# A change to a kernel

A Trainium2 kernel in Tile for eight cores. Each change is traced through the code before it is run; then its result is given, and at the end why.

## The inputs

From the reference program:

~~~python
D_MODEL = 1024
BATCH = 1
SEQ = 1024
DEPTH = 1
MIX_WIDTH = D_MODEL
POOL_CH = D_MODEL // 4
POOL_GROUPS = 4
POOL_GROUP_DIM = POOL_CH // POOL_GROUPS
POOL_WINDOWS = (2, 4, 8, 16)
CONV_CH = D_MODEL // 4
DW_CONV_LEN = 31
MEM_TOKENS = 256
MEM_HEADS = 4
MEM_CH = D_MODEL // 2
MEM_HEAD_DIM = MEM_CH // MEM_HEADS
IN_PROJ_WIDTH = POOL_CH + 2 * CONV_CH + MEM_CH
N_EXPERTS = 64
TOP_K = 8
EXPERT_DIM = D_MODEL // 4
SHARED_DIM = D_MODEL // 4
ROUTED_SCALE = 2.5
MOE_BLOCK = 128
LN_EPS = 1e-5
DEEPNORM_ALPHA = float((2 * DEPTH) ** 0.25)
DEEPNORM_BETA = float((8 * DEPTH) ** -0.25)
kernel_name = "hymba_pool_conformer_memattn_moe_deepnorm"
_drawn_inputs = setup_float32
def setup_float32(seed: int = 0) -> dict:
    key = jax.random.key(0)
    ks = jax.random.split(key, 26)
    f32 = jnp.float32
    nrm = lambda k, shape, scale: jax.random.normal(k, shape, f32) * scale
    L = DEPTH
    return {
        "x": nrm(ks[0], (BATCH, SEQ, D_MODEL), 1.0),
        "mem": nrm(ks[1], (BATCH, MEM_TOKENS, D_MODEL), 1.0),
        "w_in": nrm(ks[2], (L, D_MODEL, IN_PROJ_WIDTH), D_MODEL ** -0.5),
        "w_pool": nrm(ks[3], (L, POOL_GROUPS, POOL_GROUP_DIM, POOL_GROUP_DIM), POOL_GROUP_DIM ** -0.5),
        "pool_scale": 1.0 + nrm(ks[4], (L, POOL_CH), 0.02),
        "w_dw": nrm(ks[5], (L, DW_CONV_LEN, CONV_CH), DW_CONV_LEN ** -0.5),
        "b_dw": nrm(ks[6], (L, CONV_CH), 0.02),
        "conv_norm_g": 1.0 + nrm(ks[7], (L, CONV_CH), 0.02),
        "conv_norm_b": nrm(ks[8], (L, CONV_CH), 0.02),
        "w_kv": nrm(ks[9], (L, D_MODEL, 2 * MEM_CH), D_MODEL ** -0.5),
        "w_out": nrm(ks[10], (L, MIX_WIDTH, D_MODEL), MIX_WIDTH ** -0.5 * DEEPNORM_BETA),
        "ln1_g": 1.0 + nrm(ks[11], (L, D_MODEL), 0.02),
        "ln1_b": nrm(ks[12], (L, D_MODEL), 0.02),
        "w_router": nrm(ks[13], (L, D_MODEL, N_EXPERTS), D_MODEL ** -0.5),
        "router_bias": nrm(ks[14], (L, N_EXPERTS), 0.01),
        "w_gate": nrm(ks[15], (L, N_EXPERTS, D_MODEL, EXPERT_DIM), D_MODEL ** -0.5),
        "w_up": nrm(ks[16], (L, N_EXPERTS, D_MODEL, EXPERT_DIM), D_MODEL ** -0.5),
        "w_down": nrm(ks[17], (L, N_EXPERTS, EXPERT_DIM, D_MODEL), EXPERT_DIM ** -0.5 * DEEPNORM_BETA),
        "w_gate_sh": nrm(ks[18], (L, D_MODEL, SHARED_DIM), D_MODEL ** -0.5),
        "w_up_sh": nrm(ks[19], (L, D_MODEL, SHARED_DIM), D_MODEL ** -0.5),
        "w_down_sh": nrm(ks[20], (L, SHARED_DIM, D_MODEL), SHARED_DIM ** -0.5 * DEEPNORM_BETA),
        "ln2_g": 1.0 + nrm(ks[21], (L, D_MODEL), 0.02),
        "ln2_b": nrm(ks[22], (L, D_MODEL), 0.02),
        "mem_norm_g": 1.0 + nrm(ks[23], (D_MODEL,), 0.02),
        "mem_norm_b": nrm(ks[24], (D_MODEL,), 0.02),
    }
def setup_float32(seed=0):
    import zlib
    import numpy as np
    out = dict(_drawn_inputs(seed))
    spreads = {}
    factors = {'pool_scale': 10.256,
     'b_dw': 3.132,
     'conv_norm_g': 12.042,
     'conv_norm_b': 11.91,
     'ln2_g': 20.662,
     'ln2_b': 21.341,
     'mem_norm_g': 8.0,
     'mem_norm_b': 10.68}
    for name, (base, spread) in spreads.items():
        noise = np.random.default_rng([zlib.crc32(name.encode()), seed]).standard_normal(out[name].shape)
        drawn = base * np.exp(spread * noise) if base else spread * noise
        out[name] = __import__('jax').numpy.asarray(drawn.astype(out[name].dtype))
    for name, factor in factors.items():
        out[name] = (out[name] * factor).astype(out[name].dtype)
    return out
def setup_inputs():
    return {k: jnp.asarray(v).astype(jnp.bfloat16) for k, v in setup_float32(0).items()}
~~~

## The kernel

This version passes the check below. Parts that the changes do not touch are left out, as marked.

~~~python
import numpy as np
import ml_dtypes
import concourse.bass as bass
from concourse import mybir
F32 = mybir.dt.float32
F16 = mybir.dt.float16
BF = mybir.dt.bfloat16
U32 = mybir.dt.uint32
I32 = mybir.dt.int32
ALU = mybir.AluOpType
ACTF = mybir.ActivationFunctionType
AX = mybir.AxisListType
ALL8 = ("core_a", "core_b", "hbm")
# ... lines 14 to 31 stand in the diff
        t0 = 128 * c
        for g, w in enumerate((2, 4, 8, 16)):
            lo = w // 2
            hi = w - 1 - lo
            for t in range(128):
                a, b = max(t0 + t - lo, 0), min(t0 + t + hi + 1, 1024)
                for s in range(a, b):
# ... lines 39 to 42 left out
                    elif r < 0:
                        p16[c, r + 16, 512 + g * 128 + t] = v
                    else:
                        p16[c, r - 128 + 16, 512 + g * 128 + t] = v
        for j in range(8):
            p16[c, 8 * c + j, 1024 + j] = 1.0
        p32[c, 0:16, 0] = 0.0 if c == 0 else 1.0
# ... lines 50 to 55 stand in the diff
    return c16, p16, p32, cbf
def kernel(tc, ins, outs):
    nc = tc.nc
    x, mem = ins["x"], ins["mem"]
    out = outs[0]
    V, S, G, T, SP = nc.vector, nc.scalar, nc.gpsimd, nc.tensor, nc.sync
# ... lines 62 to 66 left out
    pid = SP.partition_id()
    from contextlib import ExitStack
    with ExitStack() as es:
        dram = es.enter_context(tc.tile_pool(name="dram", bufs=1, space=bass.MemoryType.DRAM))
        cp = es.enter_context(tc.sbuf_pool(name="cp", bufs=1))
        wp = es.enter_context(tc.sbuf_pool(name="wp", bufs=1))
        pt = es.enter_context(tc.psum_pool(name="pt", bufs=2))
        pm = es.enter_context(tc.psum_pool(name="pm", bufs=3))
        pa = es.enter_context(tc.psum_pool(name="pa", bufs=3))
        def PT(shape, dt=F16):
            return pt.tile(shape, dt, name="t", tag="t")
        def PM(shape, dt=F32):
            return pm.tile(shape, dt, name="m", tag="m")
# ... lines 80 to 102 stand in the diff
        V.memset(pw[:], -0.5)
# ... lines 104 to 115 stand in the diff
            cng = ap.tile([128, 256], BF, name="cng")
            cnb = ap.tile([128, 256], BF, name="cnb")
            wpl = ap.tile([128, 2, 128], BF, name="wpl")
            ln1g = ap.tile([128, 1024], BF, name="ln1g")
            ln1b = ap.tile([128, 1024], BF, name="ln1b")
            wr = ap.tile([128, 8, 64], BF, name="wr")
            rb = ap.tile([128, 64], BF, name="rb")
            V.memset(vecs[:], 0.0)
            V.memset(wpl[:], 0.0)
            SP.dma_start(out=cbf[:], in_=cbfd[:, :])
            SP.dma_start(out=mem_sb[:], in_=mem[0].rearrange("(t p) d -> p t d", p=128))
            SP.dma_start(out=vecs[0:8, :], in_=ins["mem_norm_g"][:].rearrange("(k p) -> k p", p=128))
            SP.dma_start(out=vecs[8:16, :], in_=ins["mem_norm_b"][:].rearrange("(k p) -> k p", p=128))
            SP.dma_start(out=vecs[16:18, :], in_=ins["pool_scale"][0].rearrange("(k p) -> k p", p=128))
            SP.dma_start(out=wkv[:], in_=ins["w_kv"][0].rearrange("(k p) c -> p k c", p=128))
            SP.dma_start(out=wdw[:], in_=ins["w_dw"][0])
            SP.dma_start(out=x_sb[:], in_=x[0, bass.ds(pid * 128, 128), :])
            SP.dma_start(out=xh[0:16, :], in_=x[0, bass.ds((pid * 128 + 1008) % 1024, 16), :])
            SP.dma_start(out=xh[16:32, :], in_=x[0, bass.ds((pid * 128 + 128) % 1024, 16), :])
            SP.dma_start(out=p32[:], in_=p32d[bass.ds(pid, 1), :, :].rearrange("o p f -> p (o f)"))
            SP.dma_start(out=c16[:], in_=c16d[:, :])
            win_v = ins["w_in"][0].rearrange("(k p) c -> p k c", p=128)
            SP.dma_start(out=win[:, :, 256:768], in_=win_v[:, :, 256:768])
            SP.dma_start(out=win[:, :, 0:256], in_=win_v[:, :, 0:256])
            SP.dma_start(out=win[:, :, 768:1280], in_=win_v[:, :, 768:1280])
            SP.dma_start(out=p16[:], in_=p16d[bass.ds(pid, 1), :, :].rearrange("o p f -> p (o f)"))
            SP.dma_start(out=bdw[:], in_=ins["b_dw"][0:1, :])
            for g in range(4):
                r0 = 64 * (g % 2)
                SP.dma_start(out=wpl[r0:r0 + 64, g // 2, r0:r0 + 64], in_=ins["w_pool"][0, g])
            SP.dma_start(out=cng[:], in_=ins["conv_norm_g"][0:1, :].to_broadcast([128, 256]))
            SP.dma_start(out=cnb[:], in_=ins["conv_norm_b"][0:1, :].to_broadcast([128, 256]))
            SP.dma_start(out=wout[:], in_=ins["w_out"][0].rearrange("(k p) c -> p k c", p=128))
            SP.dma_start(out=ln1g[:], in_=ins["ln1_g"][0:1, :].to_broadcast([128, 1024]))
            SP.dma_start(out=ln1b[:], in_=ins["ln1_b"][0:1, :].to_broadcast([128, 1024]))
            SP.dma_start(out=wr[:], in_=ins["w_router"][0].rearrange("(k p) c -> p k c", p=128))
            SP.dma_start(out=rb[:], in_=ins["router_bias"][0:1, :].to_broadcast([128, 64]))
# ... lines 153 to 160 stand in the diff
            def load_expert(ev, wgt, wdt):
# ... lines 162 to 177 stand in the diff
                    for t in range(2):
                        T.transpose(ps[:, k, 128 * t:128 * t + 128],
# ... lines 180 to 188 stand in the diff
            st = PM([128, 512])
            for k in range(8):
                T.matmul(st[:, 0:256], onesbf, memT[:, k, :], start=(k == 0), stop=(k == 7))
            for k in range(8):
                T.matmul(st[:, 256:512], onesbf, sq[:, k, :], start=(k == 0), stop=(k == 7))
            cb = PM([128, 2])
            for k in range(8):
                T.matmul(cb[:, 0:1], gwh[:, k, :], onesbf[:, 0:1], start=(k == 0), stop=False)
            for k in range(8):
                T.matmul(cb[:, 0:1], gwl[:, k, :], onesbf[:, 0:1], start=False, stop=(k == 7))
            for k in range(8):
                T.matmul(cb[:, 1:2], wkv[:, k, :], vT[:, 8 + k:9 + k], start=(k == 0), stop=(k == 7))
            kvp = PM([128, 256])
            for k in range(8):
# ... lines 203 to 230 stand in the diff
            ps = PT([128, 8, 128], BF)
            for k in range(8):
                T.transpose(ps[:, k, :], x_sb[:, k * 128:(k + 1) * 128], ibf)
            V.tensor_copy(xT[:, :, 16:144], ps[:])
            ps = PT([128, 8, 32], BF)
            for k in range(8):
                T.transpose(ps[:, k, :], xh[:, k * 128:(k + 1) * 128], ibf[0:32, 0:32])
            V.tensor_copy(xT[:, :, 0:16], ps[:, :, 0:16])
            V.tensor_copy(xT[:, :, 144:160], ps[:, :, 16:32])
            S.copy(xhT[:], ps[:])
            wps = PT([128, 2, 32], BF)
            for ct in range(2):
# ... lines 243 to 249 stand in the diff
            glu = ap.tile([128, 2, 160], F16, name="glu")
            for ct in range(2):
                va = PM([128, 160])
                vg = PM([128, 160])
                for k in range(8):
                    T.matmul(vg[:], win[:, k, 512 + ct * 128:640 + ct * 128], xT[:, k, :], start=(k == 0), stop=(k == 7))
                for k in range(8):
                    T.matmul(va[:], win[:, k, 256 + ct * 128:384 + ct * 128], xT[:, k, :], start=(k == 0), stop=(k == 7))
                th = ap.tile([128, 160], F32, name="th", tag="th", bufs=2)
                S.activation(th[:], vg[:], ACTF.Tanh, scale=0.5)
                V.scalar_tensor_tensor(glu[:, ct, :], th[:], 1.0, va[:], ALU.add, ALU.mult)
            cv = PA([128, 256])
            for ct in range(2):
                o = cv[:, ct * 128:(ct + 1) * 128]
                T.matmul(o, onesbf[0:1, :], bdw[:, ct * 128:(ct + 1) * 128], start=True, stop=False)
                for k in range(31):
                    T.matmul(o, glu[:, ct, k + 1:k + 129], diag[:, ct, k, :], start=False, stop=(k == 30))
            mxT = ap.tile([128, 8, 128], F16, name="mxT")
            def ln_stats(src_list, name):
                st6 = ap.tile([128, len(src_list), 6], F32, name="st6" + name)
                mv = ap.tile([128, 4], F32, name="mv" + name)
                for i, s_ in enumerate(src_list):
                    V.bn_stats(st6[:, i, :], s_)
                V.bn_aggr(mv[:, 0:2], st6[:].rearrange("p a b -> p (a b)"))
                V.tensor_scalar(mv[:, 2:3], mv[:, 1:2], EPS, None, ALU.add)
# ... lines 275 to 284 stand in the diff
            ps = PT([128, 2, 128])
            for ct in range(2):
                T.transpose(ps[:, ct, :], yc[:, ct * 128:(ct + 1) * 128], ident)
            V.tensor_scalar(mxT[:, 2:4, :], ps[:], 0.5, None, ALU.mult)
            uo = ap.tile([128, 256], F16, name="uo")
            uh = ap.tile([32, 256], F16, name="uh")
            up = PM([128, 256])
            for k in range(8):
                T.matmul(up[:], xT[:, k, 16:144], win[:, k, 0:256], start=(k == 0), stop=(k == 7))
            S.copy(uo[:], up[:])
            up2 = PM([32, 256])
            for k in range(8):
                T.matmul(up2[:], xhT[:, k, :], win[:, k, 0:256], start=(k == 0), stop=(k == 7))
            S.copy(uh[:], up2[:])
            dps = PM([128, 4, 128])
# ... lines 300 to 303 left out
            dT = ap.tile([128, 2, 128], F16, name="dT")
            for g in range(4):
                r0 = 64 * (g % 2)
                S.copy(dT[r0:r0 + 64, g // 2, :], dps[r0:r0 + 64, g, :])
            yp = PM([128, 2, 128])
            for c in range(2):
                T.matmul(yp[:, c, :], wpl[:, c, :], dT[:, c, :], start=True, stop=True)
            for c in range(2):
                V.tensor_scalar(mxT[:, c, :], yp[:, c, :], vT[:, 16 + c:17 + c], None, ALU.mult)
            qps = PM([128, 4, 128])
            for h in range(4):
                for k in range(8):
                    T.matmul(qps[:, h, :], win[:, k, 768 + h * 128:896 + h * 128], xT[:, k, 16:144], start=(k == 0), stop=(k == 7))
            qh = ap.tile([128, 4, 128], F16, name="qh")
# ... lines 318 to 324 stand in the diff
                    T.transpose(ps[:, 2 * h + t, :], kvg[:, 4 + h, 128 * t:128 * t + 128], ident)
            V.tensor_copy(vsb[:], ps[:].rearrange("p (h t) d -> p h t d", h=4))
            sc_ = 128.0 ** -0.5
# ... lines 328 to 336 stand in the diff
                    h = 2 * hp + hh
                    o = sp_[:, hh, :]
                    T.matmul(o, qh[:, h, :], kvg[:, h, 0:256], start=True, stop=False)
                    T.matmul(o, qh[:, h, :], kvg[:, h, 256:512], start=False, stop=False)
                    T.matmul(o, ql[:, h, :], kvg[:, h, 0:256], start=False, stop=True)
                V.tensor_reduce(nm[:, 2 * hp:2 * hp + 2], sp_[:], AX.X, ALU.max)
                V.tensor_scalar(nm[:, 2 * hp:2 * hp + 2], nm[:, 2 * hp:2 * hp + 2], -sc_, None, ALU.mult)
                for hh in range(2):
                    h = 2 * hp + hh
                    S.activation(pe[:, h, :], sp_[:, hh, :], ACTF.Exp, bias=nm[:, h:h + 1], scale=sc_, accum_out=den[:, h:h + 1])
                V.reciprocal(rden[:, 2 * hp:2 * hp + 2], den[:, 2 * hp:2 * hp + 2])
                for hh in range(2):
                    h = 2 * hp + hh
                    V.tensor_scalar(pn[:, h, :], pe[:, h, :], rden[:, h:h + 1], None, ALU.mult)
                ps = PT([128, 4, 128])
                for hh in range(2):
                    for t in range(2):
                        T.transpose(ps[:, 2 * hh + t, :], pn[:, 2 * hp + hh, 128 * t:128 * t + 128], ident)
                V.tensor_copy(pTs[:, 2 * hp:2 * hp + 2], ps[:].rearrange("p (h t) d -> p h t d", h=2))
            ops = PM([128, 4, 128])
            for h in range(4):
# ... lines 358 to 364 stand in the diff
                    T.matmul(mp[:], mxT[:, c, :], wout[:, c, n * 512:(n + 1) * 512], start=(c == 0), stop=(c == 7))
                V.scalar_tensor_tensor(r1[:, n * 512:(n + 1) * 512], x_sb[:, n * 512:(n + 1) * 512], ALPHA, mp[:], ALU.mult, ALU.add)
# ... lines 367 to 419 stand in the diff
            P1 = bp.tile([64, 1024], F16, name="P1")
# ... lines 421 to 519 stand in the diff
                inc = cc.remote_dma_broadcast_einops(rec[:], part[0:1024, :], remote_sem=cc.sems[0], rearrange="R (S p) f -> S p R f")
                cc.wait_inc(cc.sems[0], inc, acquire=[rec[:]])
            r2 = fp.tile([128, 1024], F32, name="r2")
            for n in range(2):
                f = PA([128, 512])
# ... lines 525 to 528 left out
                V.scalar_tensor_tensor(r2[:, n * 512:(n + 1) * 512], x1[:, n * 512:(n + 1) * 512], ALPHA, f[:], ALU.mult, ALU.add)
# ... lines 530 to 534 left out
            V.tensor_scalar(mv[:, 2:3], mv[:, 1:2], EPS, None, ALU.add)
            rstd_of(mv[:, 3:4], mv[:, 2:3], 1)
# ... lines 537 to 540 left out
            with tc.collective(replica_groups=GROUPS, shared_outs=[oall[:]], sems=1) as cc:
                inc = cc.remote_dma_broadcast_einops(oall[:], ob[:], remote_sem=cc.sems[0], repeat="R p f -> S p R f")
                cc.wait_inc(cc.sems[0], inc, acquire=[oall[:]])
            SP.dma_start(out=out[0].rearrange("(r p) f -> p r f", p=128), in_=oall[:])
~~~

## The check

Each version is built for the chip and then run in the instruction-level simulator with its race detector on. The run must end, and the outputs must be finite and agree with the reference within bounds. A version can fail by a data race, a semaphore race, a deadlock, NaN or inf, wrong values, a read of memory that it has not written, or a refusal by the build. The simulator fills memory that was never written with NaN and refuses most reads of bytes that still belong to an earlier tile. Tile gives a tile its slot at its first write; tiles of one tag take their slots in the order in which the code first writes them, while other ready work may be reordered; a deadlock over slots is found when the kernel is built.

## Change 1, to the kernel above

~~~diff
--- before.py
+++ after.py
@@ -14,18 +14,22 @@
 GROUPS = [list(range(8))]
 ALPHA = float(2 ** 0.25)
 EPS = 1e-5
-NPOS = 16
+CAP = 192
+HC = 96
+NX = 6
+NP = 8 + NX
 def input_shard_spec():
     return {"w_kv": (None, None, ALL8)}
 def _consts():
-    c16 = np.zeros((128, 512), np.float16)
+    c16 = np.zeros((128, 544), np.float16)
     c16[:, 0:128] = np.eye(128)
-    c16[:, 128:256] = np.arange(128)[None, :] + 1
-    c16[:, 256:384] = 128.0
-    c16[0:64, 384:448] = np.triu(np.ones((64, 64)), 1)
-    c16[0:64, 448] = np.arange(64)
-    c16[:, 456:464] = np.arange(8)[None, :] * 128 + np.arange(128)[:, None] + 1
-    c16[:, 464:465] = 1.0
+    c16[:, 128:320] = np.arange(CAP)[None, :] + 1
+    c16[:, 320:448] = CAP
+    c16[0:64, 448:512] = np.triu(np.ones((64, 64)), 1)
+    c16[0:64, 512] = np.arange(64)
+    c16[:, 513] = 1.0
+    c16[:, 520:528] = np.arange(8)[None, :] * 128 + np.arange(128)[:, None] + 1
+    c16[:, 528:533] = (np.arange(5)[None, :] + 1) * CAP
     p16 = np.zeros((8, 128, 1032), np.float16)
     p32 = np.zeros((8, 128, 16), np.float32)
     for c in range(8):
@@ -50,6 +54,7 @@
         p32[c, 16:32, 0] = 0.0 if c == 7 else 1.0
         p32[c, :, 1:9] = 8 * np.arange(8)[None, :] + c
         p32[c, :, 9] = 1024 + np.arange(128) + 1
+        p32[c, :, 10] = 1024 + HC + np.arange(128) + 1
     cbf = np.zeros((128, 256), ml_dtypes.bfloat16)
     cbf[:, 0:128] = np.eye(128)
     cbf[:, 128:256] = 1.0
@@ -80,23 +85,23 @@
         def PA(shape, dt=F32):
             return pa.tile(shape, dt, name="a", tag="a")
         xall = dram.tile([1024, 1024], F16, name="xall")
-        part = dram.tile([1152, 1024], BF, name="part")
-        c16 = cp.tile([128, 512], F16, name="c16")
+        part = dram.tile([1216, 1024], BF, name="part")
+        c16 = cp.tile([128, 544], F16, name="c16")
         cbf = cp.tile([128, 256], BF, name="cbf")
         p16 = cp.tile([128, 1032], F16, name="p16")
         p32 = cp.tile([128, 16], F32, name="p32")
         x1 = cp.tile([128, 1024], F16, name="x1")
         zero = cp.tile([128, 1024], BF, name="zero")
-        pw = cp.tile([128, 256], F32, name="pw")
-        wg_e = wp.tile([128, 4, 8, 512], BF, name="wg_e")
-        wd_e = wp.tile([128, 4, 2, 1024], BF, name="wd_e")
+        pw = cp.tile([128, 4], F32, name="pw")
+        wg_e = wp.tile([128, 6, 8, 512], BF, name="wg_e")
+        wd_e = wp.tile([128, 6, 2, 1024], BF, name="wd_e")
         wg_s = wp.tile([128, 8, 512], BF, name="wg_s")
         wd_s = wp.tile([128, 2, 1024], BF, name="wd_s")
         hTs = cp.tile([128, 2, 128], F16, name="hTs")
         ln2g = cp.tile([128, 1024], BF, name="ln2g")
         ln2b = cp.tile([128, 1024], BF, name="ln2b")
         ident = c16[:, 0:128]
-        iota1 = c16[:, 128:256]
+        iota1 = c16[:, 128:320]
         ibf = cbf[:, 0:128]
         onesbf = cbf[:, 128:256]
         V.memset(zero[:], 0.0)
@@ -104,12 +109,18 @@
         def rstd_of(dst, var_ap, n):
             G.tensor_tensor(dst, var_ap, pw[:, 0:n], ALU.pow)
         with tc.sbuf_pool(name="ap", bufs=1) as ap:
-            mem_sb = ap.tile([128, 2, 1024], BF, name="mem_sb")
-            wkv = ap.tile([128, 8, 128], BF, name="wkv")
+            win = ap.tile([128, 8, 1280], BF, name="win")
+            diag = ap.tile([128, 2, 31, 128], BF, name="diag")
             vecs = ap.tile([32, 128], BF, name="vecs")
+            vT = ap.tile([128, 32], BF, name="vT")
+            kvg = ap.tile([128, 8, 512], F16, name="kvg")
+            kvs = ap.tile([128, 512], F16, name="kvs")
+            mstk = ExitStack()
+            m1 = mstk.enter_context(tc.sbuf_pool(name="m1", bufs=1))
+            mem_sb = m1.tile([128, 2, 1024], BF, name="mem_sb")
+            wkv = m1.tile([128, 8, 128], BF, name="wkv")
             x_sb = ap.tile([128, 1024], BF, name="x_sb")
             xh = ap.tile([32, 1024], BF, name="xh")
-            win = ap.tile([128, 8, 1280], BF, name="win")
             wout = ap.tile([128, 8, 1024], BF, name="wout")
             wdw = ap.tile([31, 256], BF, name="wdw")
             bdw = ap.tile([1, 256], BF, name="bdw")
@@ -153,8 +164,6 @@
             SP.dma_start(out=wg_s[:, :, 0:256], in_=ins["w_gate_sh"][0].rearrange("(k p) c -> p k c", p=128))
             SP.dma_start(out=wg_s[:, :, 256:512], in_=ins["w_up_sh"][0].rearrange("(k p) c -> p k c", p=128))
             SP.dma_start(out=wd_s[:], in_=ins["w_down_sh"][0].rearrange("(k p) c -> p k c", p=128))
-            for i in range(9):
-                SP.dma_start(out=part[128 * i:128 * (i + 1), :], in_=zero[:])
             wgd = ins["w_gate"][0].rearrange("e (k p) c -> p e k c", p=128)
             wud = ins["w_up"][0].rearrange("e (k p) c -> p e k c", p=128)
             wdd = ins["w_down"][0].rearrange("e (k p) c -> p e k c", p=128)
@@ -162,16 +171,20 @@
                 SP.dma_start(out=wgt[:, :, 0:256], in_=wgd[:, bass.ds(ev, 1), :, :].rearrange("p o k c -> p (o k) c"))
                 SP.dma_start(out=wgt[:, :, 256:512], in_=wud[:, bass.ds(ev, 1), :, :].rearrange("p o k c -> p (o k) c"))
                 SP.dma_start(out=wdt, in_=wdd[:, bass.ds(ev, 1), :, :].rearrange("p o k c -> p (o k) c"))
-            for e in range(4):
+            for e in range(6):
                 load_expert(pid * 8 + e, wg_e[:, e], wd_e[:, e])
+                if e == 0:
+                    for i in range(4):
+                        SP.dma_start(out=part[256 * i:256 * (i + 1), :].rearrange("(a p) f -> p a f", p=128), in_=zero[:].unsqueeze(1).to_broadcast([128, 2, 1024]))
+                    SP.dma_start(out=part[1024:1152, :], in_=zero[:])
+                    SP.dma_start(out=part[1152:1216, :], in_=zero[0:64, :])
             SP.dma_start(out=ln2g[:], in_=ins["ln2_g"][0:1, :].to_broadcast([128, 1024]))
             SP.dma_start(out=ln2b[:], in_=ins["ln2_b"][0:1, :].to_broadcast([128, 1024]))
             vps = PT([128, 32], BF)
             T.transpose(vps[:], vecs[:], ibf[0:32, 0:32])
-            vT = ap.tile([128, 32], BF, name="vT")
             V.tensor_copy(vT[:], vps[:])
-            memT = ap.tile([128, 8, 256], BF, name="memT")
-            sq = ap.tile([128, 8, 256], F16, name="sq")
+            memT = m1.tile([128, 8, 256], BF, name="memT")
+            sq = m1.tile([128, 8, 256], F16, name="sq")
             for q in range(2):
                 ps = PT([128, 4, 256], BF)
                 for k in range(4):
@@ -180,9 +193,9 @@
                                     mem_sb[:, t, (4 * q + k) * 128:(4 * q + k + 1) * 128], ibf)
                 V.tensor_copy(memT[:, 4 * q:4 * q + 4, :], ps[:])
                 S.activation(sq[:, 4 * q:4 * q + 4, :], ps[:], ACTF.Square, scale=1.0 / 16.0)
-            prod = ap.tile([128, 8, 128], F32, name="prod")
-            gwh = ap.tile([128, 8, 128], F16, name="gwh")
-            gwl = ap.tile([128, 8, 128], F16, name="gwl")
+            prod = m1.tile([128, 8, 128], F32, name="prod")
+            gwh = m1.tile([128, 8, 128], F16, name="gwh")
+            gwl = m1.tile([128, 8, 128], F16, name="gwl")
             V.tensor_tensor(prod[:], wkv[:], vT[:, 0:8].unsqueeze(2).to_broadcast([128, 8, 128]), ALU.mult)
             V.tensor_copy(gwh[:], prod[:])
             V.tensor_tensor(gwl[:], prod[:], gwh[:], ALU.subtract)
@@ -203,28 +216,30 @@
                 T.matmul(kvp[:], gwh[:, k, :], memT[:, k, :], start=(k == 0), stop=False)
             for k in range(8):
                 T.matmul(kvp[:], gwl[:, k, :], memT[:, k, :], start=False, stop=(k == 7))
-            mu = ap.tile([128, 256], F32, name="mu")
-            msq = ap.tile([128, 256], F32, name="msq")
-            var = ap.tile([128, 256], F32, name="var")
-            rsm = ap.tile([128, 256], F32, name="rsm")
+            mu = m1.tile([128, 256], F32, name="mu")
+            msq = m1.tile([128, 256], F32, name="msq")
+            var = m1.tile([128, 256], F32, name="var")
+            rsm = var
             cbs = ap.tile([128, 2], F32, name="cbs")
             V.tensor_scalar(mu[:], st[:, 0:256], 1.0 / 1024, None, ALU.mult)
             V.tensor_tensor(msq[:], mu[:], mu[:], ALU.mult)
             V.scalar_tensor_tensor(var[:], st[:, 256:512], 0.25, msq[:], ALU.mult, ALU.subtract)
             V.tensor_scalar(var[:], var[:], 0.0, EPS, ALU.max, ALU.add)
-            rstd_of(rsm[:], var[:], 256)
+            S.activation(var[:], var[:], ACTF.Sqrt)
+            V.reciprocal(rsm[:], var[:])
             V.tensor_scalar(cbs[:, 0:1], cb[:, 0:1], -1.0, None, ALU.mult)
             V.tensor_copy(cbs[:, 1:2], cb[:, 1:2])
-            t1 = ap.tile([128, 256], F32, name="t1")
-            kvs = ap.tile([128, 512], F16, name="kvs")
+            t1 = msq
             V.scalar_tensor_tensor(t1[:], mu[:], cbs[:, 0:1], kvp[:], ALU.mult, ALU.add)
             V.tensor_tensor(t1[:], t1[:], rsm[:], ALU.mult)
             V.tensor_scalar(kvs[:, 0:256], t1[:], cbs[:, 1:2], None, ALU.add)
             V.scalar_tensor_tensor(kvs[:, 256:512], t1[:], cbs[:, 1:2], kvs[:, 0:256], ALU.add, ALU.subtract)
-            kvg = ap.tile([128, 8, 512], F16, name="kvg")
             with tc.collective(replica_groups=GROUPS, shared_outs=[kvg[:]], sems=1) as cc:
                 inc = cc.remote_dma_broadcast_einops(kvg[:], kvs[:], remote_sem=cc.sems[0], repeat="R p f -> S p R f")
                 cc.wait_inc(cc.sems[0], inc, acquire=[kvg[:]])
+            mstk.close()
+            astk = ExitStack()
+            a2 = astk.enter_context(tc.sbuf_pool(name="a2", bufs=1, reuse_waits="tile"))
             xT = ap.tile([128, 8, 160], BF, name="xT")
             xhT = ap.tile([128, 8, 32], BF, name="xhT")
             V.tensor_scalar(xh[:], xh[:], p32[0:32, 0:1], None, ALU.mult)
@@ -243,7 +258,6 @@
                 T.transpose(wps[:, ct, 0:31], wdw[:, ct * 128:(ct + 1) * 128], ibf[0:31, 0:31])
             wdT = ap.tile([128, 2, 32], F32, name="wdT")
             V.tensor_scalar(wdT[:, :, 0:31], wps[:, :, 0:31], 0.5, None, ALU.mult)
-            diag = ap.tile([128, 2, 31, 128], BF, name="diag")
             for ct in range(2):
                 for k in range(31):
                     V.tensor_scalar(diag[:, ct, k, :], ibf, wdT[:, ct, k:k + 1], None, ALU.mult)
@@ -275,10 +289,10 @@
                 rstd_of(mv[:, 3:4], mv[:, 2:3], 1)
                 return mv
             mv = ln_stats([cv[:]], "c")
-            yl = ap.tile([128, 256], F32, name="yl")
+            yl = a2.tile([128, 256], F32, name="yl")
             V.scalar_tensor_tensor(yl[:], cv[:], mv[:, 0:1], cng[:], ALU.subtract, ALU.mult)
             V.scalar_tensor_tensor(yl[:], yl[:], mv[:, 3:4], cnb[:], ALU.mult, ALU.add)
-            yth = ap.tile([128, 256], F32, name="yth")
+            yth = a2.tile([128, 256], F32, name="yth")
             S.activation(yth[:], yl[:], ACTF.Tanh, scale=0.5)
             yc = ap.tile([128, 256], F16, name="yc")
             V.scalar_tensor_tensor(yc[:], yth[:], 1.0, yl[:], ALU.add, ALU.mult)
@@ -318,7 +332,7 @@
             ql = ap.tile([128, 4, 128], F16, name="ql")
             S.copy(qh[:], qps[:])
             V.tensor_tensor(ql[:], qps[:], qh[:], ALU.subtract)
-            vsb = ap.tile([128, 4, 2, 128], F16, name="vsb")
+            vsb = a2.tile([128, 4, 2, 128], F16, name="vsb")
             ps = PT([128, 8, 128])
             for h in range(4):
                 for t in range(2):
@@ -328,9 +342,9 @@
             nm = ap.tile([128, 4], F32, name="nm")
             den = ap.tile([128, 4], F32, name="den")
             rden = ap.tile([128, 4], F32, name="rden")
-            pe = ap.tile([128, 4, 256], F32, name="pe")
-            pn = ap.tile([128, 4, 256], F16, name="pn")
-            pTs = ap.tile([128, 4, 2, 128], F16, name="pTs")
+            pe = a2.tile([128, 4, 256], F32, name="pe")
+            pn = a2.tile([128, 4, 256], F16, name="pn")
+            pTs = a2.tile([128, 4, 2, 128], F16, name="pTs")
             for hp in range(2):
                 sp_ = PM([128, 2, 256])
                 for hh in range(2):
@@ -358,7 +372,7 @@
                 for t in range(2):
                     T.matmul(ops[:, h, :], vsb[:, h, t, :], pTs[:, h, t, :], start=(t == 0), stop=(t == 1))
             S.copy(mxT[:, 4:8, :], ops[:])
-            r1 = ap.tile([128, 1024], F32, name="r1")
+            r1 = a2.tile([128, 1024], F32, name="r1")
             for n in range(2):
                 mp = PA([128, 512])
                 for c in range(8):
@@ -367,53 +381,57 @@
             mv = ln_stats([r1[:, 0:512], r1[:, 512:1024]], "1")
             V.scalar_tensor_tensor(r1[:], r1[:], mv[:, 0:1], ln1g[:], ALU.subtract, ALU.mult)
             V.scalar_tensor_tensor(x1[:], r1[:], mv[:, 3:4], ln1b[:], ALU.mult, ALU.add)
-            with tc.collective(replica_groups=GROUPS, shared_outs=[xall[:]], sems=1) as cc:
-                inc = cc.remote_dma_broadcast_einops(xall[:], x1[:], remote_sem=cc.sems[0], repeat="R p f -> S (R p) f")
-                cc.wait_inc(cc.sems[0], inc, acquire=[xall[:]])
-            x1T = ap.tile([128, 8, 128], F16, name="x1T")
-            ps = PT([128, 8, 128])
-            for k in range(8):
-                T.transpose(ps[:, k, :], x1[:, k * 128:(k + 1) * 128], ident)
-            S.copy(x1T[:], ps[:])
-            lg = PM([128, 64])
-            for k in range(8):
-                T.matmul(lg[:], x1T[:, k, :], wr[:, k, :], start=(k == 0), stop=(k == 7))
-            rt = ap.tile([128, 6, 64], F32, name="rt")
-            rs_ = ap.tile([128, 12], F32, name="rs_")
-            gt = ap.tile([128, 64], F16, name="gt")
-            S.activation(rt[:, 0, :], lg[:], ACTF.Tanh, scale=0.5)
-            V.tensor_scalar(rt[:, 1, :], rt[:, 0, :], 0.5, 0.5, ALU.mult, ALU.add)
-            V.tensor_tensor(rt[:, 2, :], rt[:, 1, :], rb[:], ALU.add)
-            V.max(rs_[:, 0:8], rt[:, 2, :])
-            V.match_replace(rt[:, 3, :], rs_[:, 0:8], rt[:, 2, :], -1e30)
-            V.tensor_tensor(rt[:, 4, :], rt[:, 2, :], rt[:, 3, :], ALU.not_equal)
-            V.scalar_tensor_tensor(rt[:, 5, :], rt[:, 1, :], 1.0, rt[:, 4, :], ALU.mult, ALU.mult, accum_out=rs_[:, 8:9])
-            V.reciprocal(rs_[:, 9:10], rs_[:, 8:9])
-            V.tensor_scalar(gt[:], rt[:, 5, :], rs_[:, 9:10], 2.5, ALU.mult, ALU.mult)
-            ps = PT([64, 128])
-            T.transpose(ps[:], gt[:], ident)
-            gTs = ap.tile([64, 128], F16, name="gTs")
-            V.tensor_copy(gTs[:], ps[:])
             gTa = cp.tile([64, 8, 128], F16, name="gTa")
-            with tc.collective(replica_groups=GROUPS, shared_outs=[gTa[:]], sems=1) as cc:
-                inc = cc.remote_dma_broadcast_einops(gTa[:], gTs[:], remote_sem=cc.sems[0], repeat="R e t -> S e R t")
-                cc.wait_inc(cc.sems[0], inc, acquire=[gTa[:]])
+            with tc.collective(replica_groups=GROUPS, shared_outs=[xall[:], gTa[:]], sems=2) as cc:
+                inc1 = cc.remote_dma_broadcast_einops(xall[:], x1[:], remote_sem=cc.sems[0], repeat="R p f -> S (R p) f")
+                x1T = a2.tile([128, 8, 128], F16, name="x1T")
+                ps = PT([128, 8, 128])
+                for k in range(8):
+                    T.transpose(ps[:, k, :], x1[:, k * 128:(k + 1) * 128], ident)
+                S.copy(x1T[:], ps[:])
+                lg = PM([128, 64])
+                for k in range(8):
+                    T.matmul(lg[:], x1T[:, k, :], wr[:, k, :], start=(k == 0), stop=(k == 7))
+                rt = a2.tile([128, 6, 64], F32, name="rt")
+                rs_ = a2.tile([128, 12], F32, name="rs_")
+                gt = a2.tile([128, 64], F16, name="gt")
+                S.activation(rt[:, 0, :], lg[:], ACTF.Tanh, scale=0.5)
+                V.tensor_scalar(rt[:, 1, :], rt[:, 0, :], 0.5, 0.5, ALU.mult, ALU.add)
+                V.tensor_tensor(rt[:, 2, :], rt[:, 1, :], rb[:], ALU.add)
+                V.max(rs_[:, 0:8], rt[:, 2, :])
+                V.match_replace(rt[:, 3, :], rs_[:, 0:8], rt[:, 2, :], -1e30)
+                V.tensor_tensor(rt[:, 4, :], rt[:, 2, :], rt[:, 3, :], ALU.not_equal)
+                V.scalar_tensor_tensor(rt[:, 5, :], rt[:, 1, :], 1.0, rt[:, 4, :], ALU.mult, ALU.mult, accum_out=rs_[:, 8:9])
+                V.reciprocal(rs_[:, 9:10], rs_[:, 8:9])
+                V.tensor_scalar(gt[:], rt[:, 5, :], rs_[:, 9:10], 2.5, ALU.mult, ALU.mult)
+                ps = PT([64, 128])
+                T.transpose(ps[:], gt[:], ident)
+                gTs = a2.tile([64, 128], F16, name="gTs")
+                V.tensor_copy(gTs[:], ps[:])
+                inc2 = cc.remote_dma_broadcast_einops(gTa[:], gTs[:], remote_sem=cc.sems[1], repeat="R e t -> S e R t")
+                cc.wait_inc(cc.sems[1], inc2, acquire=[gTa[:]])
+                cc.wait_inc(cc.sems[0], inc1, acquire=[xall[:]])
             gu = PM([128, 512])
             for k in range(8):
                 T.matmul(gu[:], x1T[:, k, :], wg_s[:, k, :], start=(k == 0), stop=(k == 7))
-            sg = ap.tile([128, 256], F32, name="sg")
-            hs = ap.tile([128, 256], F16, name="hs")
+            sg = a2.tile([128, 256], F32, name="sg")
+            hs = a2.tile([128, 256], F16, name="hs")
             S.activation(sg[:], gu[:, 0:256], ACTF.Silu)
             V.tensor_tensor(hs[:], sg[:], gu[:, 256:512], ALU.mult)
             ps = PT([128, 2, 128])
             for t in range(2):
                 T.transpose(ps[:, t, :], hs[:, t * 128:(t + 1) * 128], ident)
             V.tensor_copy(hTs[:], ps[:])
-        with tc.sbuf_pool(name="bp", bufs=1, reuse_waits="tile") as bp, tc.sbuf_pool(name="b2", bufs=2, reuse_waits="tile") as b2, tc.sbuf_pool(name="b3", bufs=3, reuse_waits="tile") as b3:
-            wg_f = bp.tile([128, 4, 8, 512], BF, name="wg_f")
-            wd_f = bp.tile([128, 4, 2, 1024], BF, name="wd_f")
-            for e in range(4):
-                load_expert(pid * 8 + 4 + e, wg_f[:, e], wd_f[:, e])
+            astk.close()
+        with ExitStack() as bs:
+            bp = bs.enter_context(tc.sbuf_pool(name="bp", bufs=1, reuse_waits="tile"))
+            b2 = bs.enter_context(tc.sbuf_pool(name="b2", bufs=2, reuse_waits="tile"))
+            b6 = bs.enter_context(tc.sbuf_pool(name="b6", bufs=6, reuse_waits="tile"))
+            b4 = bs.enter_context(tc.sbuf_pool(name="b4", bufs=4, reuse_waits="tile"))
+            wg_f = bp.tile([128, 2, 8, 512], BF, name="wg_f")
+            wd_f = bp.tile([128, 2, 2, 1024], BF, name="wd_f")
+            for e in range(2):
+                load_expert(pid * 8 + 6 + e, wg_f[:, e], wd_f[:, e])
             gflat = gTa[:].rearrange("e r t -> e (r t)")
             mask = bp.tile([64, 1024], F16, name="mask")
             incl = bp.tile([64, 1024], F16, name="incl")
@@ -421,99 +439,148 @@
             V.tensor_scalar(mask[:], gflat, 0.0, None, ALU.is_gt)
             V.tensor_tensor_scan(incl[:], mask[:], mask[:], 0.0, ALU.add, ALU.max)
             V.tensor_tensor(P1[:], incl[:], mask[:], ALU.mult)
-            cnt = bp.tile([64, 4], F32, name="cnt")
-            ci = bp.tile([64, 2], I32, name="ci")
-            xe = bp.tile([64, 1], F16, name="xe")
-            V.tensor_scalar(cnt[:, 0:1], incl[:, 1023:1024], -1.0, 0.0, ALU.add, ALU.max)
-            V.tensor_copy(ci[:, 0:1], cnt[:, 0:1])
-            V.tensor_single_scalar(ci[:, 1:2], ci[:, 0:1], 7, ALU.logical_shift_right)
-            V.tensor_copy(xe[:], ci[:, 1:2])
-            V.tensor_copy(cnt[:, 1:2], ci[:, 1:2])
-            stp = PM([64, 1])
-            T.matmul(stp[:], c16[0:64, 384:448], xe[:], start=True, stop=True)
-            V.tensor_copy(cnt[:, 2:3], stp[:])
-            dj = bp.tile([64, 8], F32, name="dj")
-            aj = bp.tile([64, 8], F32, name="aj")
-            sel = bp.tile([64, 16], F16, name="sel")
-            b1 = bp.tile([64, 8], F16, name="b1")
+            sel = bp.tile([64, NP], F16, name="sel")
             V.tensor_copy(sel[:, 0:8], p16[0:64, 1024:1032])
-            V.tensor_scalar(dj[:], p32[0:64, 1:9], cnt[:, 2:3], None, ALU.subtract)
-            V.tensor_scalar(aj[:], dj[:], 0.0, None, ALU.is_ge)
-            V.scalar_tensor_tensor(sel[:, 8:16], dj[:], cnt[:, 1:2], aj[:], ALU.is_lt, ALU.mult)
-            V.scalar_tensor_tensor(b1[:], dj[:], 1.0, sel[:, 8:16], ALU.add, ALU.mult)
-            bjp = PM([128, 16])
-            T.matmul(bjp[:, 0:8], c16[0:64, 256:384], b1[:], start=True, stop=True)
-            T.matmul(bjp[0:1, 8:16], c16[0:64, 448:449], sel[:, 8:16], start=True, stop=True)
-            ejs = bp.tile([1, 8], I32, name="ejs")
-            bjs = bp.tile([128, 8], F32, name="bjs")
-            V.tensor_copy(ejs[:], bjp[0:1, 8:16])
-            V.tensor_copy(bjs[:], bjp[:, 0:8])
-            psl = PM([128, 8, 32])
-            for tt in range(8):
-                T.matmul(psl[:, tt, 0:16], P1[:, tt * 128:(tt + 1) * 128], sel[:], start=True, stop=True)
-                T.matmul(psl[:, tt, 16:32], gTa[:, tt, :], sel[:], start=True, stop=True)
-            Psel = bp.tile([128, 8, 16], F32, name="Psel")
-            TG = bp.tile([128, 8, 16, 2], F16, name="TG")
-            V.tensor_copy(Psel[:, :, 0:8], psl[:, :, 0:8])
-            V.tensor_tensor(Psel[:, :, 8:16], psl[:, :, 8:16], bjs[:].unsqueeze(1).to_broadcast([128, 8, 8]), ALU.subtract)
-            V.tensor_copy(TG[:, :, :, 0], c16[:, 456:464].unsqueeze(2).to_broadcast([128, 8, 16]))
-            V.tensor_copy(TG[:, :, :, 1], psl[:, :, 16:32])
-            def expert_block(i):
-                if i < 4:
-                    wg, wd = wg_e[:, i], wd_e[:, i]
-                elif i < 8:
-                    wg, wd = wg_f[:, i - 4], wd_f[:, i - 4]
-                else:
-                    wgt = b2.tile([128, 8, 512], BF, name="wgx")
-                    wdt = b2.tile([128, 2, 1024], BF, name="wdx")
-                    load_expert(SP.value_load(ejs[0:1, i - 8:i - 7], min_val=0, max_val=63), wgt, wdt[:])
-                    wg, wd = wgt[:], wdt[:]
-                R = b2.tile([128, 8, 128], F16, name="R")
+            Psel = bp.tile([128, 8, NP], F32, name="Psel")
+            TG = bp.tile([128, 8, NP, 2], F16, name="TG")
+            V.tensor_copy(TG[:, :, :, 0], c16[:, 520:528].unsqueeze(2).to_broadcast([128, 8, NP]))
+            def tables(lo, hi):
+                n = hi - lo
+                psl = PM([128, 8, 2, n])
+                for tt in range(8):
+                    T.matmul(psl[:, tt, 0, :], P1[:, tt * 128:(tt + 1) * 128], sel[:, lo:hi], start=True, stop=True)
+                    T.matmul(psl[:, tt, 1, :], gTa[:, tt, :], sel[:, lo:hi], start=True, stop=True)
+                return psl
+            psl = tables(0, 8)
+            V.tensor_copy(Psel[:, :, 0:8], psl[:, :, 0, :])
+            V.tensor_copy(TG[:, :, 0:8, 1], psl[:, :, 1, :])
+            def index(i):
+                R = b2.tile([128, 8, CAP], F16, name="R")
                 for tt in range(8):
                     V.tensor_scalar(R[:, tt, :], iota1, Psel[:, tt, i:i + 1], None, ALU.is_equal)
-                tb = PM([128, 2])
-                for tt in range(8):
-                    T.matmul(tb[:], R[:, tt, :], TG[:, tt, i, :], start=(tt == 0), stop=(tt == 7))
-                gi = b3.tile([128, 1], U32, name="gi")
-                si = b3.tile([128, 1], U32, name="si")
-                zf = b3.tile([128, 2], F32, name="zf")
-                V.tensor_scalar(gi[:], tb[:, 0:1], -1.0, 0.0, ALU.add, ALU.max)
-                V.tensor_scalar(zf[:, 0:1], tb[:, 0:1], 0.0, p32[:, 9:10], ALU.is_equal, ALU.mult)
-                V.scalar_tensor_tensor(si[:], tb[:, 0:1], -1.0, zf[:, 0:1], ALU.add, ALU.add)
-                V.tensor_copy(zf[:, 1:2], tb[:, 1:2])
-                xg = b3.tile([128, 1024], F16, name="xg")
-                G.indirect_dma_start(out=xg[:], out_offset=None, in_=xall[:, :],
-                                     in_offset=bass.IndirectOffsetOnAxis(ap=gi[:, 0:1], axis=0))
-                ps = PT([128, 8, 128])
-                for k in range(8):
-                    T.transpose(ps[:, k, :], xg[:, k * 128:(k + 1) * 128], ident)
-                xgT = b2.tile([128, 8, 128], F16, name="xgT")
-                S.copy(xgT[:], ps[:])
-                gu = PM([128, 512])
-                for k in range(8):
-                    T.matmul(gu[:], xgT[:, k, :], wg[:, k, :], start=(k == 0), stop=(k == 7))
-                sg = b2.tile([128, 256], F32, name="sg")
-                h = b2.tile([128, 256], F16, name="h")
-                S.activation(sg[:], gu[:, 0:256], ACTF.Silu)
-                V.scalar_tensor_tensor(h[:], sg[:], zf[:, 1:2], gu[:, 256:512], ALU.mult, ALU.mult)
-                ps2 = PT([128, 2, 128])
-                for t in range(2):
-                    T.transpose(ps2[:, t, :], h[:, t * 128:(t + 1) * 128], ident)
-                hT = b2.tile([128, 2, 128], F16, name="hT")
-                V.tensor_copy(hT[:], ps2[:])
-                y = b3.tile([128, 1024], BF, name="y")
-                for n in range(2):
-                    yp = PA([128, 512])
-                    for t in range(2):
-                        T.matmul(yp[:], hT[:, t, :], wd[:, t, n * 512:(n + 1) * 512], start=(t == 0), stop=(t == 1))
-                    if n == 0:
-                        V.tensor_copy(y[:, 0:512], yp[:])
-                    else:
-                        S.copy(y[:, 512:1024], yp[:])
-                G.indirect_dma_start(out=part[:, :], out_offset=bass.IndirectOffsetOnAxis(ap=si[:, 0:1], axis=0),
-                                     in_=y[:], in_offset=None, compute_op=ALU.add)
-            for i in range(NPOS):
-                expert_block(i)
+                tb = PM([HC, 2, 2])
+                for c in range(2):
+                    for tt in range(8):
+                        T.matmul(tb[:, c, :], R[:, tt, c * HC:(c + 1) * HC], TG[:, tt, i, :], start=(tt == 0), stop=(tt == 7))
+                gi = b6.tile([HC, 2], U32, name="gi")
+                si = b6.tile([HC, 2], U32, name="si")
+                zf = b6.tile([HC, 4], F32, name="zf")
+                V.tensor_scalar(gi[:], tb[:, :, 0], -1.0, 0.0, ALU.add, ALU.max)
+                V.scalar_tensor_tensor(zf[:, 0:2], tb[:, :, 0], 0.0, p32[0:HC, 9:11], ALU.is_equal, ALU.mult)
+                V.scalar_tensor_tensor(si[:], tb[:, :, 0], -1.0, zf[:, 0:2], ALU.add, ALU.add)
+                V.tensor_copy(zf[:, 2:4], tb[:, :, 1])
+                xg = []
+                for c in range(2):
+                    xc = b4.tile([HC, 1024], F16, name="xg%d" % c)
+                    G.indirect_dma_start(out=xc[:], out_offset=None, in_=xall[:, :],
+                                         in_offset=bass.IndirectOffsetOnAxis(ap=gi[:, c:c + 1], axis=0))
+                    xg.append(xc)
+                return xg, si, zf
+            def weights(i):
+                if i < 6:
+                    return wg_e[:, i], wd_e[:, i]
+                if i < 8:
+                    return wg_f[:, i - 6], wd_f[:, i - 6]
+                wgt = b2.tile([128, 8, 512], BF, name="wgx")
+                wdt = b2.tile([128, 2, 1024], BF, name="wdx")
+                load_expert(SP.value_load(ejs[0:1, i - 8:i - 7], min_val=0, max_val=63), wgt, wdt[:])
+                return wgt[:], wdt[:]
+            def xpose(xg):
+                xgT = b2.tile([128, 8, 2, HC], F16, name="xgT")
+                for q in range(2):
+                    ps = PT([128, 4, 2, HC])
+                    for k in range(4):
+                        for c in range(2):
+                            T.transpose(ps[:, k, c, :], xg[c][:, (4 * q + k) * 128:(4 * q + k + 1) * 128], ident[0:HC, 0:HC])
+                    S.copy(xgT[:, 4 * q:4 * q + 4], ps[:])
+                return xgT
+            def hidden(xgT, wg):
+                xf = xgT[:].rearrange("p k c n -> p k (c n)")
+                gp = PM([128, 2, CAP])
+                up = PM([128, 2, CAP])
+                for j in range(2):
+                    for k in range(8):
+                        T.matmul(gp[:, j, :], wg[:, k, j * 128:(j + 1) * 128], xf[:, k, :], start=(k == 0), stop=(k == 7))
+                sg = b2.tile([128, 2, CAP], F32, name="sg")
+                S.activation(sg[:], gp[:], ACTF.Silu)
+                for j in range(2):
+                    for k in range(8):
+                        T.matmul(up[:, j, :], wg[:, k, 256 + j * 128:384 + j * 128], xf[:, k, :], start=(k == 0), stop=(k == 7))
+                hT = b2.tile([128, 2, CAP], BF, name="hT")
+                V.tensor_tensor(hT[:], sg[:], up[:], ALU.mult)
+                return hT
+            prev = []
+            def down(hT, wd, zf, si):
+                cur = []
+                for c in range(2):
+                    y = b4.tile([HC, 1024], BF, name="y%d" % c)
+                    for n in range(2):
+                        yp = PA([HC, 512])
+                        for t in range(2):
+                            T.matmul(yp[:], hT[:, t, c * HC:(c + 1) * HC], wd[:, t, n * 512:(n + 1) * 512], start=(t == 0), stop=(t == 1))
+                        if n == 0:
+                            V.tensor_scalar(y[:, 0:512], yp[:], zf[:, 2 + c:3 + c], None, ALU.mult)
+                        else:
+                            S.activation(y[:, 512:1024], yp[:], ACTF.Copy, scale=zf[:, 2 + c:3 + c])
+                    G.indirect_dma_start(out=part[:, :], out_offset=bass.IndirectOffsetOnAxis(ap=si[:, c:c + 1], axis=0),
+                                         in_=y[:], in_offset=None, compute_op=ALU.add)
+            def extras():
+                cnt = bp.tile([64, 4], F32, name="cnt")
+                kk = bp.tile([64, 8], F32, name="kk")
+                xe = bp.tile([64, 1], F16, name="xe")
+                V.tensor_copy(cnt[:, 0:1], incl[:, 1023:1024])
+                V.tensor_scalar(kk[:, 0:5], c16[0:64, 528:533], cnt[:, 0:1], 0.0, ALU.is_lt, ALU.add, accum_out=cnt[:, 1:2])
+                V.tensor_copy(xe[:], cnt[:, 1:2])
+                stp = PM([64, 1])
+                T.matmul(stp[:], c16[0:64, 448:512], xe[:], start=True, stop=True)
+                V.tensor_copy(cnt[:, 2:3], stp[:])
+                dj = bp.tile([64, NX], F32, name="dj")
+                aj = bp.tile([64, NX], F32, name="aj")
+                b1 = bp.tile([64, NX], F16, name="b1")
+                V.tensor_scalar(dj[:], p32[0:64, 1:1 + NX], cnt[:, 2:3], None, ALU.subtract)
+                V.tensor_scalar(aj[:], dj[:], 0.0, None, ALU.is_ge)
+                V.scalar_tensor_tensor(sel[:, 8:NP], dj[:], cnt[:, 1:2], aj[:], ALU.is_lt, ALU.mult)
+                V.scalar_tensor_tensor(b1[:], dj[:], 1.0, sel[:, 8:NP], ALU.add, ALU.mult)
+                bjp = PM([128, 16])
+                T.matmul(bjp[:, 0:NX], c16[0:64, 320:448], b1[:], start=True, stop=True)
+                T.matmul(bjp[0:1, 8:8 + NX], c16[0:64, 512:513], sel[:, 8:NP], start=True, stop=True)
+                T.matmul(bjp[0:1, 14:15], c16[0:64, 513:514], xe[:], start=True, stop=True)
+                ejs = bp.tile([1, 8], I32, name="ejs")
+                bjs = bp.tile([128, NX], F32, name="bjs")
+                V.tensor_copy(ejs[:, 0:7], bjp[0:1, 8:15])
+                V.tensor_copy(bjs[:], bjp[:, 0:NX])
+                psl = tables(8, NP)
+                V.tensor_tensor(Psel[:, :, 8:NP], psl[:, :, 0, :], bjs[:].unsqueeze(1).to_broadcast([128, 8, NX]), ALU.subtract)
+                V.tensor_copy(TG[:, :, 8:NP, 1], psl[:, :, 1, :])
+                return ejs
+            ET = mybir.EngineType
+            with tc.manual_schedule(engines={ET.PE, ET.Pool, ET.DVE, ET.Activation}):
+                NF = 9
+                tabs = [index(0), index(1)]
+                ejs = extras()
+                tabs.append(index(2))
+                xT_ = xpose(tabs[0][0])
+                wdp = hp = None
+                for i in range(NF):
+                    wg, wd = weights(i)
+                    nx = xpose(tabs[i + 1][0]) if i + 1 < NF else None
+                    h = hidden(xT_, wg)
+                    if i + 3 < NF:
+                        tabs.append(index(i + 3))
+                    if i:
+                        down(hp, wdp, tabs[i - 1][2], tabs[i - 1][1])
+                    xT_, hp, wdp = nx, h, wd
+                down(hp, wdp, tabs[NF - 1][2], tabs[NF - 1][1])
+            nxr = nc.values_load(ejs[0:1, 6:7], min_val=0, max_val=48)
+            def more(j):
+                if j >= NX:
+                    return
+                with tc.If(nxr > 8 * j):
+                    xg, si, zf = index(8 + j)
+                    wg, wd = weights(8 + j)
+                    down(hidden(xpose(xg), wg), wd, zf, si)
+                    more(j + 1)
+            more(1)
         with tc.sbuf_pool(name="fp", bufs=1) as fp:
             rec = fp.tile([128, 8, 1024], BF, name="rec")
             with tc.collective(replica_groups=GROUPS, shared_outs=[rec[:]], sems=1) as cc:
~~~

### Trace

1. Hunks in order.
   - Constants: CAP=192, HC=96, NX=6, NP=14; `c16` becomes 544 wide with moved columns; `p32` gains column 10.
   - Tiles: `part` has 1216 rows; `pw` is [128,4]; `wg_e`/`wd_e` hold six experts; `iota1` has 192 columns.
   - Pools: `m1` nests in `ap` and closes; `a2` then opens. `win`, `diag`, `vT`, `kvg`, `kvs` sit in `ap`.
   - Zeroing of `part` moves after expert 0's load.
   - KV norm: Sqrt plus reciprocal, with `rsm = var` and `t1 = msq`.
   - One collective carries `xall` and `gTa`, with two semaphores.
   - Expert phase: two 96-row halves per block, a software pipeline under `manual_schedule`, extras under nested `tc.If`.

2. Constant columns. Do the readers match? Identity is 0:128, iota 128:320, CAP 320:448, triangle 448:512, expert ids 512, ones 513, token ids 520:528, thresholds 528:533. `extras` reads 448:512, 320:448, 512:513, 513:514 and 528:533; `TG` reads 520:528. All agree. The largest id, 1024, and the threshold 960 are exact in fp16.

3. SBUF, first phase, bytes per partition.
   - `cp`: 1088+512+2064+64+2048+2048+16+512+2048+2048+2048 = 14496.
   - `wp`: 49152+24576+8192+4096 = 86016. Together 100512.
   - `ap`: `win` 20480, `diag` 15872, `vecs`+`vT` 320, `kvg` 8192, `kvs` 1024, `x_sb`+`xh` 4096, `wout` 16384, five 512-byte tiles 2560, `ln1g`+`ln1b` 4096, `wr`+`rb` 1152, `cbs` 32, `xT` 2560, `xhT` 512, `wdT` 256, `glu` 640, `th` 1280, `mxT` 2048, statistics about 160, `yc`/`uo`/`uh`/`dT` 2048, `qh`+`ql` 2048, `nm`/`den`/`rden` 96. About 85856.
   - `m1`: 4096+2048+4096+4096+4096+2048+2048+3072 = 25600. `a2`: about 21952, in the same place.
   - Total about 211968, plus about 32 for padding. The Trainium skill gives roughly 208 KiB usable after the descriptor scratch, 212992. It fits with about 1 KiB left.

4. SBUF, expert phase. `bp` is about 31900 (24576 of weights, 6144 of masks, the rest small). `b2` is (3072+3072+1536+768+8192+4096)·2 = 41472. `b6` is about 576. `b4` is 4·2048·4 = 32768. With 100512 this gives about 207200, below the limit.

5. PSUM. Pools still hold 2+3+3 = 8 banks. `gp` and `up` are 2·192·4 = 1536 bytes each; `PT([128, 4, 2, HC])` is 768·2 = 1536; `psl` is 512 bytes at n=8. Does a second `start=True` in a bank damage an open sum? In `hidden`, j=0 completes its eight matmuls before j=1 starts; in `index`, c=0 completes before c=1. A start clears bits and not data, so finished sums stay.

6. KV norm. `var` is clamped at 0 plus EPS, so Sqrt and reciprocal are finite. `t1` overwrites `msq` only after `var` has consumed it; `rsm` aliases `var`, which has no later reader under its old meaning. The remaining printed `rstd_of` calls use one column, so `pw` width 4 is enough.

7. Pool reuse. Can `a2` overwrite bytes still in use? `kvs`, the source of the remote send, is in `ap`, not `m1`; the other `m1` tiles are read by tracked instructions before close. `a2` waits per tile. `gTs` is in `a2`, and its send is a tracked reader before `b4` reuses the bytes.

8. Joint collective. `inc1` goes to `cc.sems[0]` and `inc2` to `cc.sems[1]`; each wait uses its own semaphore and count. `gTa` has no reader before its acquire, and `xall` none before its own. No increment can satisfy the other wait.

9. Slot tables. Rank 1..192 matches `iota1` in the base block. With count 193, thresholds below 193 number one, so `cnt[:,1:2]`=1, dj=0, `bjs`=192, and rank 193 becomes 1. At count 192, `192 < 192` is false. Extras total at most 8192/192, below 43, against 8·6 = 48 places. An empty place gives Psel=0, which matches no iota entry. `bjp` writes 8:14 and 14; the read of 8:15 is wholly written.

10. Indices. An empty slot gives `tb`=0: `gi`=0, and `si` = -1+1025+p = 1024+p for c=0, or 1120+p for c=1. The last is 1215, the last row of `part`. Rows within one scatter are unique. All 1216 rows are zeroed: four times 256, then 128, then 64. Scatters all name `part[:, :]` as written, so the framework orders each after the zeroing and after the preceding accumulate.

11. Operands. `xpose` transposes [96,128] with a 96×96 identity into [128,96]; even runs suit 2-byte output. `hT[:, t, c*HC:(c+1)*HC]` gives 96 rows for `yp`. GpSimd touches only SBUF and DRAM. Each Vector instruction has at most one PSUM tensor. `zf[:, 2+c:3+c]` is written from `tb[:, :, 1]` and is an fp32 per-partition scale, which ScalarE's scale operand takes as a pointer.

12. Pipeline. Can slots lock under the fixed order?
   - At i=0: `xpose` of block 1, `hidden` of 0, `index(3)`, no `down`.
   - At i=4: `xpose` 5, `hidden` 4, `index(7)`, `down` 3. Live `si`/`zf` are 3..7, five of six. Live gathers are at most three of four. `xgT` holds 4 and 5; `hT` holds 3 and 4, with 2 freed by the `down` of i=3.
   - At i=5, `index(8)` needs the extra columns, written by `extras` before the loop.
   - At i=8 no `nx` is made; the closing `down` takes block 8.
   In `extras` the PM tiles `stp`, `bjp` and `psl` are each drained by a Vector copy preceding their reuse. Every wait points backwards in program order.

13. Overflow branch. Core c takes extra 8j+c. The loop handles j=0; `nxr > 8 * j` for j=1 means more than eight extras in all. The count is global, so all cores agree. At j=5 the index is 13, inside NP=14, and `ejs[0:1, 5:6]` is written.

14. Weighing: no fault followed from any step. The riskiest new demand is the first-phase SBUF sum, closed by 211968 against about 208 KiB, helped by `rsm = var` and `t1 = msq`. The riskiest new access is the fixed-order pipeline, closed by the slot counts of step 12. A pass is forecast, with the thin space margin and the conditional region as residual risk.

Verdict before the run: it passes the check (chance of passing: 75 in 100).

### Result

The version passed the check.

## Why change 1 passed

A near version deadlocked:

~~~text
concourse.bass_interp.DeadlockException: Deadlock detected!
Tile zf_1215 (needed by I-1217, InstTensorScalarPtr from kernel.py::468) is waiting for a slot of tag 'zf' (without tag= or offset=, a tile's tag is its name) of pool 'b4' (bufs=4); all of that tag's slots are held by zf_1115, zf_869, zf_910, zf_994.
If the tiles on a line above must be live at the same time, raise bufs= for their tag or give some of them another tag.
Core 0, ins I-1218, InstTensorScalarPtr from kernel.py::469 deadlocked waiting for instruction I-1217, InstTensorScalarPtr from kernel.py::468 to complete in instruction I-1218
[cut]
~~~

From that version to this one:

~~~diff
--- before.py
+++ after.py
@@ -427,4 +427,5 @@
             bp = bs.enter_context(tc.sbuf_pool(name="bp", bufs=1, reuse_waits="tile"))
             b2 = bs.enter_context(tc.sbuf_pool(name="b2", bufs=2, reuse_waits="tile"))
+            b6 = bs.enter_context(tc.sbuf_pool(name="b6", bufs=6, reuse_waits="tile"))
             b4 = bs.enter_context(tc.sbuf_pool(name="b4", bufs=4, reuse_waits="tile"))
             wg_f = bp.tile([128, 2, 8, 512], BF, name="wg_f")
@@ -462,7 +463,7 @@
                     for tt in range(8):
                         T.matmul(tb[:, c, :], R[:, tt, c * HC:(c + 1) * HC], TG[:, tt, i, :], start=(tt == 0), stop=(tt == 7))
-                gi = b4.tile([HC, 2], U32, name="gi")
-                si = b4.tile([HC, 2], U32, name="si")
-                zf = b4.tile([HC, 4], F32, name="zf")
+                gi = b6.tile([HC, 2], U32, name="gi")
+                si = b6.tile([HC, 2], U32, name="si")
+                zf = b6.tile([HC, 4], F32, name="zf")
                 V.tensor_scalar(gi[:], tb[:, :, 0], -1.0, 0.0, ALU.add, ALU.max)
                 V.scalar_tensor_tensor(zf[:, 0:2], tb[:, :, 0], 0.0, p32[0:HC, 9:11], ALU.is_equal, ALU.mult)
~~~

The place most likely to break is the slot count of `si` and `zf` under `tc.manual_schedule`, which fixes the Vector engine's order. Each `index(i)` writes a new `zf`, and `down` for that block is its last reader. Three calls precede the loop and trip 0 issues `index(3)` with no `down`. In trip 1, `tabs.append(index(i + 3))` writes block 4's `zf` before `down(hp, wdp, tabs[i - 1][2], tabs[i - 1][1])` reads block 0's. Blocks 0 to 4 are then live: five tiles.

With `b4`, four slots exist. The message matches: `zf_1215` waits, and four earlier tiles hold every slot. The write, I-1217, needs block 0's slot, whose reader in `down(0)` stands behind it on the Vector queue. That the fifth tile is block 4's is a likely reading, as the message names tiles and not blocks.

`b6 = bs.enter_context(tc.sbuf_pool(name="b6", bufs=6, reuse_waits="tile"))` gives six. Block 6 reuses block 0's slot in trip 3, after `down(0)` of trip 1. The deciding rule, that a tile waits for a free slot of its tag, comes from the message. The near version's deadlock arose in the build, so no program reached a chip.

The trace in hindsight. Step 12 decided it: in trip 4 it holds blocks 3 to 7, "five of six", and the recount agrees, since `index(7)` precedes `down(3)`. It checked a steady trip; the peak of five is first reached in trip 1, at `index(4)`.

Recounted, the sums 14496, 86016, 85856 and 211968 hold, as do `si` up to row 1215 and 42 extras at most against 48 places.

Step 7's tracking of sends and step 10's ordering of scatters rest on the framework, not on printed lines. The pass settles for this build the space margin of step 3. Whether the overflow branch of step 13 was entered is not shown by the result.

To carry over. When a software pipeline under a fixed engine order is deepened, count for each tag the tiles written before the oldest one's last reader in program order, from the first trips on, and compare that with `bufs`.
